# A change to a kernel

A Trainium2 kernel in raw Bass. Each change is traced through the code before it is run; then its result is given, and at the end why.

## The inputs

From the reference program:

~~~python
D_MODEL = 2048
BATCH = 1
SEQ = 256
DEPTH = 1
HEAD_DIM = 128
N_MIX_HEADS = D_MODEL // HEAD_DIM
A_HEADS = N_MIX_HEADS // 4
B_HEADS = (N_MIX_HEADS - A_HEADS) // 2
C_HEADS = N_MIX_HEADS - A_HEADS - B_HEADS
A_DK = HEAD_DIM
A_DV = HEAD_DIM
A_W = A_HEADS * A_DK
B_W = B_HEADS * HEAD_DIM
C_W = C_HEADS * HEAD_DIM
MIX_W = A_W + B_W + C_W
IN_SPLITS = [A_W, A_W, A_W, A_W, B_W, B_W, B_W, B_HEADS, C_W, C_W, C_W]
IN_COLS = sum(IN_SPLITS)
A_CHUNK = 64
B_Q_BLOCK = 128
C_BLOCK = 256
C_TOPK = 3
C_Q_BLOCK = 64
D_FF = 5632
CONV_W = 3
PLE_DIM = 256
EPS = 1e-6
TINY = 1e-30
NEG = -1e30
MIX_WIDTH = D_MODEL
BLOCK = 128
SWA_HEADS = 16
SWA_KV_HEADS = 2
SWA_HEAD_DIM = 64
SWA_GROUP = SWA_HEADS // SWA_KV_HEADS
WINDOW = 128
REL_BUCKETS = 32
REL_MAX_DIST = 128
MLA_HEADS = 8
MLA_Q_RANK = 384
MLA_KV_RANK = 128
MLA_NOPE_DIM = 128
MLA_ROPE_DIM = 64
MLA_V_DIM = 128
MLA_QK_DIM = MLA_NOPE_DIM + MLA_ROPE_DIM
ROPE_THETA = 10000.0
D_FF_2 = 4 * D_MODEL
OFF_SWA_Q = 0
def setup_inputs(seed=0):
    out = dict(first_inputs(seed))
    for name, value in second_inputs(seed + 1).items():
        if name != "x":
            out[name + "_2"] = value
    return out
def setup_inputs(seed=0):
    import zlib
    import numpy as np
    out = dict(_drawn_inputs(seed))
    spreads = {}
    factors = {'attn_norm': 3.946,
     'fox_bf': 4.395,
     'hgrn_onorm': 8.0,
     'fox_qnorm': 8.0,
     'fox_knorm': 8.0,
     'moba_qnorm': 8.0,
     'moba_knorm': 8.0,
     'ffn_norm': 4.233,
     'conv_b': 8.0,
     'ple_norm': 64.0,
     'b_mod_2': 5.096,
     'attn_norm_g_2': 8.0,
     'swa_sinks_2': 200.0,
     'rel_bias_2': 12.301,
     'mla_q_norm_g_2': 31.587,
     'mla_kv_norm_g_2': 38.469,
     'mlp_norm_g_2': 22.836,
     'final_norm_g_2': 21.845}
    for name, (base, spread) in spreads.items():
        noise = np.random.default_rng([zlib.crc32(name.encode()), seed]).standard_normal(out[name].shape)
        drawn = base * np.exp(spread * noise) if base else spread * noise
        out[name] = __import__('jax').numpy.asarray(drawn.astype(out[name].dtype))
    for name, factor in factors.items():
        out[name] = (out[name] * factor).astype(out[name].dtype)
    return out
~~~

## The kernel

This version passes the check below. Parts that the changes do not touch are left out, as marked.

~~~python
from contextlib import ExitStack
import numpy as np
import concourse.bass as bass
from concourse import mybir
F32 = mybir.dt.float32
F32R = mybir.dt.float32r
ACT = mybir.ActivationFunctionType
ALU = mybir.AluOpType
AX = mybir.AxisListType
P = 128
T = 256
DM = 2048
# ... lines 13 to 20 left out
SWA_H, SWA_D, SWA_KV = 16, 64, 2
MLA_H, MLA_N, MLA_R = 8, 128, 64
MLA_QR, MLA_KVR = 384, 128
# ... lines 24 to 26 left out
SLOPES = [float(np.float32(2.0) ** np.float32(-8.0 * (i + 1) / C_H)) for i in range(C_H)]
# ... lines 28 to 35 left out
U_IN2 = 15
# ... lines 37 to 39 left out
UNITS = U_A + U_B + U_C + 2 * U_OUT + U_FFN1 + U_PLEP + U_PLEG + U_IN2 + U_UQ + U_UKV + 2 * U_OUT + U_FFN2
# ... lines 41 to 62 left out
        before = dict(self.n)
# ... lines 64 to 75 left out
def timed(*events):
    return stages(*[n for _, n in sorted(events, key=lambda e: e[0])])
HA = timed((H_EXP, "exp_nf"), (H_EXP, "lb_exp"), (H_LN, "ln"), (H_SIGQ, "sig_q"), (H_V + 1, "vtok"),
           *[(H_LV + H_STEP * n + 1, f"exp{m}") for n, m in enumerate(LVL + [128])], (H_GATE, "sig_g"),
           (H_END, "at01"), (H_END + 1, "sq"), (H_END + 2, "rms"))
HV = timed((H_EXP, "lb_d"), (H_LNIN, "ln_in"), (H_SCAN, "w_free_q"), (H_SILUQ, "silu_q"),
           *[(H_LV + H_STEP * n + d, f"{w}{m}") for n, m in enumerate(LVL + [128]) for d, w in ((0, "dec"), (1, "kq"))],
           (H_GATE + 1, "silu_g"), (H_END + 2, "rstd"), (H_END + 4, "done"))
HP = timed((H_V, "vT"), *[(H_LV + H_STEP * n, f"lvl{m}") for n, m in enumerate([0] + LVL + [128])],
           (H_END + 1, "o"), (H_END + 2, "var"), (H_END + 4, "rstd"))
def build(nc, a):
    ctx = ExitStack()
    with ctx:
        base = [16512]
        def at(name, shape, off_kb, dt=F32):
            return nc.alloc_sbuf_tensor_at(name, shape, dt, offset=base[0] + int(off_kb * 1024))
        def sem(name):
            return ctx.enter_context(nc.semaphore(name))
        raw = at("raw", [P, RAW, 2048], 0)
        wh = at("wh", [P, HS, 1024], 32, F32R)
        wl = at("wl", [P, HS, 1024], 48, F32R)
        modraw = at("modraw", [P, MOD_SLOTS, 1024], 64)
        cb = at("cb", [P, 2048], 72)
        tbias = at("tbias", [P, SWA_H, T], 112)
        x = at("x", [P, KB, T], 80)
        xs = at("xs", [P, KB, 2, T], 96, F32R)
        mix = at("mix", [P, KB, T], 128)
        xc = at("xc", [P, KB // 2, 2, T], 128, F32R)
        rstd_a = at("rstd_a", [P, T], 143)
        tk_a = at("tk_a", [P, 3, T], 140)
        xm = at("xm", [P, KB // 2, 2, T], 144, F32R)
        cum = at("cum", [P, A_H, T], 132)
        gsig = at("gsig", [P, A_H, T], 128)
        sec = at("sec", [P, 37, T], 144)
        xd = at("xd", [P, KB, 2, T + 2], 148, F32R)
        sec2 = at("sec2", [P, U_IN2 + 1, T], 96)
        lat = at("lat", [P, 28, T], 148)
        xlat = at("xlat", [P, 4, 2, T], 136, F32R)
        S0, S1 = 0, 19
        ident = at("ident", [P, P], 181)
        ones = at("ones", [P, P], 181.5)
        dist = at("dist", [P, T], 182)
        causal = at("causal", [P, T], 183)
        par = at("par", [P, NPAR], 184)
        mod = at("mod", [P, 6 * KB], 185.75)
        modp = at("modp", [P, NMOD], 186.25)
        gmod = at("gmod", [P, 2 * KB], 187)
        small = at("small", [P, 64], 187.125)
        stat = lambda J, n: small[:, 8 * (J % 3) + 2 * n:8 * (J % 3) + 2 * n + 2]
        fqt = small[:, 24:24 + 2 * B_H]
        gsc = at("gsc", [P, 2], 187.375)
        T0 = 187.5
        sq = at("sq", [P, 2, 4, T], T0)
        rstd = at("rstd", [P, T + 2], T0 + 9)
        yn = at("yn", [P, 4, T], T0 + 10.25)
        tb = at("tb", [P, 2, T + 2], T0 + 14.5)
        tk = at("tk", [P, 2, T], T0 + 10)
        pin = at("pin", [P, 2, T], T0 + 12)
        crow = at("crow", [KB, P], T0 + 14)
        cexp = at("cexp", [KB, P], T0 + 14.5)
        sqs = at("sqs", [P, 4, T], T0 + 15)
        kk = at("kk", [P, A_H, T], T0)
        kq = at("kq", [P, A_H, T], T0 + 4)
        atd = at("atd", [P, 2, 512], T0 + 8)
        at01 = at("at01", [P, 512], T0 + 12)
        vtok = at("vtok", [P, 2, 512], T0 + 14)
        hmask = at("hmask", [P, 8, P], 128 + 8)
        prob = at("prob", [P, 3, 3 * P], T0)
        probT = at("probT", [P, 2, 3 * P], T0 + 4.5)
        vt = at("vt", [P, 2, 8 * P], T0 + 9)
        gtmp = at("gtmp", [B_H, T], T0 + 17)
        fsum = at("fsum", [B_H, T], T0 + 17)
        fkey = at("fkey", [P, T], T0 + 18, F32R)
        hsq = at("hsq", [P, 2, 512], T0)
        hrs = at("hrs", [P, T], T0 + 4)
        hpair = at("hpair", [P, T], T0 + 5, F32R)
        strip = at("strip", [P, 2 * B_H - 1 + P], T0 + 19)
        apair = at("apair", [P, T], T0 + 1, F32R)
        pick = at("pick", [P, 2 * B_H], T0 + 19.625, F32R)
        hsq4 = at("hsq4", [P, 4, T], 136)
        hvr = at("hvr", [P, 2, T], 142)
        cossin = at("cossin", [P, 2, T], T0 + 17)
        perm = at("perm", [P, 2 * P + MLA_R // 2], T0 + 19)
        rtmp = at("rtmp", [P, 2, T], T0 + 3)
        relb = at("relb", [REL + 1, SWA_H], 180.5)
        oneh = at("oneh", [REL + 1, 384], T0 + 12)
        rrow = at("rrow", [SWA_H, 384], T0 + 13.5)
        up = at("up", [P, 2, T], 144)
        yf = at("yf", [P, 2, T], 146)
        hs = at("hs", [P, CH, 2, T], 148, F32R)
        hs2 = [at("hs2a", [P, CH, 2, T], 128, F32R), at("hs2b", [P, CH, 2, T], 64, F32R)]
        y = at("y", [P, KB, T], 96)
        rcol = small[:, 24:26]
        rstd_b = at("rstd_b", [P, T + 2], 146)
        px = at("px", [P, 2, 2, T], 148 + 2 * CH_LAST, F32R)
        hg = at("hg", [P, 2, T + 2], 164)
        cv = at("cv", [P, 2, T], 166.25)
        gel = at("gel", [P, CH, T], 168.25)
        tap_col = lambda n, j, i: par[:, COLS["conv"][0] + 4 * (CH * n + j) + i:COLS["conv"][0] + 4 * (CH * n + j) + i + 1]
        PS = [ctx.enter_context(nc.psum_tensor(f"ps{i}", [P, 512], F32)) for i in range(8)]
        rel_dram = nc.dram_tensor("rel_rows", [SWA_H, 384], F32, kind="Internal").ap()
        c_dram = nc.dram_tensor("c_silu", [KB, P], F32, kind="Internal").ap()
        s_raw = [sem(f"raw_loaded{i}") for i in range(RAW)]
        s_round, s_split, s_used, s_evac = map(sem, ("hi_rounded", "lo_ready", "half_used", "block_taken"))
        s_modl = [sem(f"mod_loaded{i}") for i in range(MOD_SLOTS)]
        s_modu, s_mod = sem("mod_used"), sem("mod_ready")
        s_dch = sem("dve_chain")
        s_par, s_p, s_c, s_hm, s_cs, s_cact = map(sem, (
            "params_loaded", "p_loaded", "c_loaded", "hmask_loaded", "cossin_loaded", "c_exp_ready"))
        s_crow, s_cw, s_cb = map(sem, ("c_silu_ready", "c_silu_written", "c_spread"))
        s_x = [sem(f"x_loaded{g}") for g in range(4)]
        s_w0, s_const = sem("first_half_loaded"), sem("constants_loaded")
        s_hc, s_scl, s_tap = sem("low_half_copied"), sem("block_scaled"), sem("last_tap_ready")
        s_ones = sem("ones_ready")
        s_sqr = sem("squares_merged")
        s_w2 = sem("third_half_loaded")
        s_pick, s_fT, s_fq = sem("selectors_ready"), sem("gate_sums_transposed"), sem("gate_sums_by_query")
        s_sh = sem("shift_split")
        s_ch, s_cl = sem("latent_hi_ready"), sem("latent_pair_ready")
        s_sq, s_sqh, s_sqs, s_ssq, s_rms, s_yn, s_yh, s_xs = map(sem, (
            "squares_ready", "squares_halved", "squares_added", "square_sums", "rms_ready", "normed",
            "x_hi_ready", "x_pair_ready"))
        s_ha, s_hv, s_hp = map(sem, ("hgrn_act", "hgrn_dve", "hgrn_pe"))
        s_hsq, s_hss, s_hrms, s_hr, s_hb, s_hn, s_qk = map(sem, (
            "head_squares", "head_square_sums", "head_rms", "head_rstd", "head_rstd_spread",
            "head_normed", "qk_ready"))
        s_vT, s_vt, s_fa, s_fv = map(sem, ("v_transposed", "v_tokens", "gate_act", "gate_dve"))
        s_sc, s_lg, s_nm, s_ex, s_pr, s_tr, s_pt, s_pv, s_oe = map(sem, (
            "scores_ready", "scores_taken", "neg_max_ready", "exp_ready", "probs_ready",
            "probs_transposed", "probsT_copied", "pv_ready", "out_taken"))
        s_rl, s_rp, s_rr, s_rw, s_rb = map(sem, (
            "rel_loaded", "rel_rows_psum", "rel_rows_sbuf", "rel_rows_written", "bias_loaded"))
        s_pm, s_kvr = map(sem, ("rope_swapped", "rope_done"))
        s_conv, s_gel, s_hy, s_hh, s_h = map(sem, ("conv_ready", "gelu_ready", "h_ready", "h_hi_ready", "h_pair_ready"))
        s_ps, s_pled = map(sem, ("ple_sigmoid", "ple_added"))
        s_lsq, s_rcol, s_rrow, s_yx = map(sem, ("last_squares", "root_by_token", "root_spread", "x_weighted"))
        s_fin, s_out = map(sem, ("final_ready", "out_stored"))
        block = ctx.enter_context(nc.Block())
        cols = lambda name: par[:, COLS[name][0]:COLS[name][0] + COLS[name][1]]
        col = lambda name, k=0: par[:, COLS[name][0] + k:COLS[name][0] + k + 1]
        SH1, SC1, G1, SH2, SC2, G2 = (mod[:, KB * i:KB * (i + 1)] for i in range(6))
        GAIN = {**{n: cols(n) for n in ("attn", "ffn", "ple")}, "attn2": gmod[:, 0:KB], "mlp2": gmod[:, KB:2 * KB]}
        FIRST = {}
        u0 = b0 = 0
        for name, nu, nb in (("A", U_A, 16), ("B", U_B, 19), ("C", U_C, 18), ("out", U_OUT, 16), ("outb", U_OUT, 16),
                             ("ffn1", U_FFN1 - KB // 4, 2 * (D_FF // P) + KB * NC1), ("plep", U_PLEP, 8),
                             ("down1", KB // 4, KB), ("pleg", U_PLEG, 16),
                             ("in2", U_IN2, U_IN2), ("uq", U_UQ, 6), ("ukv", U_UKV, 8),
                             ("out2", U_OUT, 16), ("out2b", U_OUT, 16), ("ffn2", U_FFN2, NC2 * (CH + KB))):
            FIRST[name] = (u0, b0)
            u0 += nu
            b0 += nb
        FIRST["end"] = (u0, b0)
        assert u0 == UNITS
        J_FOX, J_MOBA, J_SWA, J_MLA = 0, B_H, B_H + C_H, B_H + C_H + SWA_H
        J_END = J_MLA + MLA_H
        N_ATTN, N_FFN, N_PLE, N_ATTN2, N_MLP2, N_FINAL = range(6)
        XS = {}
        n = 0
        for name, k in (("attn", 16), ("mix", 16), ("ffn", 16), ("p", 2), ("ple", 16), ("attn2", 16),
                        ("mix2", 16), ("mlp2", 16), ("mlp2n", 16)):
            XS[name] = n
            n += k
        RSTD = {n: rstd_a if n == N_ATTN else rstd_b if n == N_ATTN2 else rstd for n in range(6)}
        def gemm_blocks(kind, h):
            if kind == "full":
                return [(0, [(t, 8 * h + t) for t in range(8)], h == 0, h == 1)]
            if kind == "eight":
                return [(h, [(t, t) for t in range(8)], True, True)]
            if kind == "quad":
                return [(2 * h + b, [(4 * b + k, k) for k in range(4)], True, True) for b in range(2)]
            raise ValueError(kind)
        NBLK = {"full": 1, "eight": 2, "quad": 4}
        XPAIR = [xs[:, k, :, :] for k in range(KB)]
        XFFN = XPAIR[0:8] + [xc[:, k, :, :] for k in range(8)]
        XP = [px[:, k, :, :] for k in range(2)]
        XD = [xd[:, k, :, :] for k in range(KB)]
        XOF = {"attn": XPAIR, "ffn": XFFN, "ple": XPAIR, "attn2": XD, "mlp2": XD}
        SPLIT_COLS = {U_A + U_B - 1: (32, 64), FIRST["in2"][0] + U_IN2 - 1: (64, P)}
        XLAT = [xlat[:, k, :, :] for k in range(4)]
        XMIX = {"out": [xm[:, k, :, :] for k in range(KB // 2)] + XPAIR[8:16], "out2": XPAIR[8:16] + XPAIR[0:8]}
        SCALED = {"B": U_A, "C": U_A + U_B, "out": U_A + U_B + U_C,
                  "pleg": U_A + U_B + U_C + 2 * (D_FF // P)}
        SCALED["in2"] = SCALED["pleg"] + U_PLEG
        SCALED["ffn2"] = SCALED["in2"] + U_IN2
        hpairs = lambda buf, n=CH: [buf[:, j, :, :] for j in range(n)]
        EARLY_SUMS = 2
        FIRST_BLOCKS, ENTRY_SUMS = 4, {5: (0, 1), 6: (2,), 7: (3,)}
        MOD_UNIT = 5
        JOB_LAG = 3
        LEVELS = LVL + [128]
        FOX_V, FOX_J, MOBA_N = 8, 13, 2 * U_C - 8
# ... lines 268 to 274 stand in the diff
        summed_to = lambda n, i=0: sqs[:, n % 2, :] if n else sqs[:, i, :]
        MERGES = lambda n: 3 * (n - 1) if n else 0
        def share(n, i, first, end):
            i, m = i - first, end - first
            return range(n * i // m, n * (i + 1) // m) if 0 <= i < m else ()
        normed_in = lambda u: share(KB, u, 3, 14)
        LATE_MODS = 18
# ... lines 282 to 288 stand in the diff
        qt = lambda t: slice(t * P, (t + 1) * P)
        into = lambda j: strip[:, 2 * B_H - 1 - j:2 * B_H - 1 - j + P]
        spread = lambda j: pick[:, j:j + 1].to_broadcast([P, P])
        low_rows = lambda n: slice(32, 32 + n)
        part = lambda t: slice(P * t, P * (2 * t + 1))
        keys = lambda t: P * (t + 1)
        def fox_job(h):
            return dict(scores=lambda t: [(sec[:, S0 + h, qt(t)], sec[:, S0 + B_H + h, 0:keys(t)]),
                                          (spread(h), fkey[:, 0:keys(t)])],
                        bias=causal, scale=1.0, slope=None, sink=None, row=lambda t: fqt[:, B_H * t + h:B_H * t + h + 1],
                        v=[vt[:, q, h * P:(h + 1) * P] for q in range(2)], rows=slice(0, P), out=mix[:, A_H + h, :])
        def moba_job(h):
# ... lines 301 to 307 stand in the diff
        FIRST_KEY = KEY_HALVES.index(1)
        VALUES_IN = sum(LATENT_BANKS[:KEY_HALVES.index(1, FIRST_KEY + 1) + 1])
        _dst = [iter([lat[:, o + q:o + q + 2, :].rearrange("p a t -> p (a t)") for o, n in parts for q in range(0, n, 2)])
# ... lines 311 to 317 stand in the diff
            return dict(scores=lambda t: [(sec2[:, SWA_Q[h // 2], qt(t)], sec2[:, SWA_K[h % 2], 0:keys(t)])],
                        bias=tbias[:, h, ::-1], scale=SWA_D ** -0.5, slope=None, sink=col("sink", h),
                        v=[vt[:, 0, qt(q)] for q in range(2)], rows=r, out=mix[r, h // 2, :])
        def mla_job(h):
            return dict(scores=lambda t: [(lat[:, QN + h, qt(t)], lat[:, KN + h, 0:keys(t)]),
                                          (lat[:, QR + h // 2, qt(t)], sec2[:, KR_HALF[h % 2], 0:keys(t)])],
                        bias=causal, scale=(MLA_N + MLA_R) ** -0.5, slope=None, sink=None,
                        v=[vt[:, q, h * P:(h + 1) * P] for q in range(2)], rows=slice(0, P), out=mix[:, 8 + h, :])
        @block.sync
        def _(sp):
            def load_x(g):
                sp.dma_start(x[:, 4 * g:4 * g + 4, :], a["x"][:, 4 * g:4 * g + 4, :]).then_inc(s_x[g], 16)
            sp.dma_start(par[:, :], a["par"]).then_inc(s_par, 16)
            load_x(0)
            sp.dma_start(raw[:, 0, 0:1024], a["w"][0, :, 0:1024]).then_inc(s_w0, 16)
            load_x(1)
            sp.dma_start(raw[:, 0, 1024:2048], a["w"][0, :, 1024:2048]).then_inc(s_raw[0], 16)
            sp.dma_start(raw[:, 1, 0:1024], a["w"][1, :, 0:1024]).then_inc(s_w2, 16)
            sp.dma_start(raw[:, 1, 1024:2048], a["w"][1, :, 1024:2048]).then_inc(s_raw[1], 16)
            load_x(2)
            load_x(3)
            for u in range(2, RAW):
                sp.dma_start(raw[:, u, :], a["w"][u, :, :]).then_inc(s_raw[u], 16)
            for dst, src in ((ident[:, :], a["ident"]), (dist[:, :], a["dist"]), (causal[:, :], a["causal"])):
                sp.dma_start(dst, src).then_inc(s_const, 16)
            sp.dma_start(hmask[:, :, :], a["hmask"]).then_inc(s_hm, 16)
            rounds, rest = divmod(UNITS - RAW, RAW)
            with sp.Fori(0, rounds) as i:
                for r in range(RAW):
                    sp.wait_ge(s_split, i * (2 * RAW) + 2 * r + 2)
                    sp.dma_start(raw[:, r:r + 1, :],
                                 a["w"][bass.ds(i * RAW + (RAW + r), 1), :, :].rearrange("a p n -> p a n")
                                 ).then_inc(s_raw[r], 16)
            for r in range(rest):
                u = RAW * (rounds + 1) + r
                sp.wait_ge(s_split, 2 * (u - RAW) + 2)
                sp.dma_start(raw[:, r, :], a["w"][u, :, :]).then_inc(s_raw[r], 16)
            for q in range(4):
                sp.wait_ge(s_fin, q + 1)
                sp.dma_start(a["out"][:, 4 * q:4 * q + 4, :], y[:, 4 * q:4 * q + 4, :]).then_inc(s_out, 16)
            sp.wait_ge(s_out, 64)
        @block.gpsimd
        def _(pool):
            pool.dma_start(crow[:, :], a["c"]).then_inc(s_c, 16)
            pool.wait_ge(s_raw[1], 16)
            for n in range(MOD_SLOTS):
                pool.dma_start(modraw[:, n, :], a["wmod"][n, :, :]).then_inc(s_modl[n], 16)
            pool.wait_ge(s_crow, 1)
            pool.dma_start(c_dram, crow[:, :]).then_inc(s_cw, 16)
            pool.wait_ge(s_cw, 16)
            pool.dma_start(cb[:, :], bass.AP(tensor=c_dram.tensor, offset=0, ap=[[0, P], [1, KB * P]])).then_inc(s_cb, 16)
            with pool.Fori(0, POOL_MODS // MOD_SLOTS - 1) as i:
                for n in range(MOD_SLOTS):
                    pool.wait_ge(s_modu, i * MOD_SLOTS + n + 1)
                    pool.dma_start(modraw[:, n:n + 1, :],
                                   a["wmod"][bass.ds(i * MOD_SLOTS + (MOD_SLOTS + n), 1), :, :]
                                   .rearrange("a p n -> p a n")).then_inc(s_modl[n], 16)
            def mod_loads(m0, m1):
                for m in range(m0, m1):
                    pool.wait_ge(s_modu, m - MOD_SLOTS + 1)
                    pool.dma_start(modraw[:, m % MOD_SLOTS, :], a["wmod"][m, :, :]).then_inc(s_modl[m % MOD_SLOTS], 16)
            pool.wait_ge(s_xs, XS["p"] + 2)
            pool.dma_start(relb[:, :], a["rel"]).then_inc(s_rl, 16)
            pool.dma_start(oneh[:, :], a["oneh"]).then_inc(s_rl, 16)
            mod_loads(POOL_MODS, POOL_MODS + MOD_SLOTS)
            pool.wait_ge(s_rr, 1)
            pool.dma_start(rel_dram, rrow[:, :]).then_inc(s_rw, 16)
            pool.wait_ge(s_rw, 16)
            pool.wait_ge(s_used, 2 * FIRST["in2"][0])
            for g in range(4):
                src = bass.AP(tensor=rel_dram.tensor, offset=g * 4 * 384, ap=[[1, P], [384, 4], [1, T]])
                pool.dma_start(tbias[:, 4 * g:4 * g + 4, :], src).then_inc(s_rb, 16)
            mod_loads(POOL_MODS + MOD_SLOTS, POOL_MODS + 2 * MOD_SLOTS)
            pool.wait_ge(s_ssq, SUMS(N_ATTN2 + 1))
            pool.dma_start(cossin[:, :, :], a["cossin"]).then_inc(s_cs, 16)
            pool.dma_start(perm[:, :], a["perm"]).then_inc(s_cs, 16)
            mod_loads(POOL_MODS + 2 * MOD_SLOTS, NMOD)
        @block.tensor
        def _(pe):
            c = Counts(pe, h=0, b=0, hp=0)
            def unit(kind, src, xwait=None, between=None, joined=False, split=False):
                for half in range(2):
# ... lines 400 to 404 left out
                    for bi, tiles, first, last in gemm_blocks(kind, half):
# ... lines 406 to 408 left out
                        for n, (t, k) in enumerate(tiles):
# ... lines 410 to 412 left out
                            s, e = first and n == 0, last and n == len(tiles) - 1
# ... lines 414 to 659 left out
            def pleg(i):
                if i == REL_AT:
                    pe.wait_ge(s_rl, 32)
                    nc.tensor.matmul(PS[5][0:SWA_H, 0:384], relb[:, :], oneh[:, :], start=True, stop=True).then_inc(s_rp, 1)
# ... lines 664 to 667 left out
            def swa(i):
                if i == 4:
                    square_sums(N_ATTN2)
                if i == VT_AT:
                    pe.wait_ge(s_rr, 1)
                    pe.wait_ge(s_evac, FIRST["in2"][1] + SWA_V + 1)
                    for t in range(2):
                        m = nc.tensor.transpose(PS[7][:, qt(t)], sec2[:, SWA_V, qt(t)], ident[:, :])
                    m.then_inc(s_vT, 1)
                if i == LAT + 1:
                    pe.wait_ge(s_hsq, 13)
                    pe.wait_ge(s_oe, J_SWA + SWA_EARLY - JOB_LAG)
# ... lines 680 to 683 left out
                for j in swa_steps(i):
                    if j == JOB_LAG:
                        pe.wait_ge(s_vt, 7)
                    if j == SWA_EARLY:
                        pe.wait_ge(s_hrms, 4)
                    if j % 2 == 0 and j < SWA_H:
                        pe.wait_ge(s_evac, FIRST["in2"][1] + SWA_Q[j // 2] + 1)
                    job_step(J_SWA, swa_job, SWA_H, j)
            pe.wait_ge(s_sh, 2)
            for u in range(U_IN2):
                unit("full", XD, XS["attn2"] if u == 0 else None, lambda q: swa(2 * u + q), True, u == KR)
            pe.wait_ge(s_cl, 3)
            for n in range(2 * (U_UQ + U_UKV)):
                swa(2 * U_IN2 + n)
                r = n - ROPE_AT
# ... lines 699 to 730 left out
            def mla(i):
# ... lines 732 to 736 left out
                if i < MLA_H // 2:
                    v_transposes(7, lat[:, VN:VN + MLA_H, :], i)
# ... lines 739 to 771 left out
        def _(act):
# ... lines 773 to 1116 left out
            def rel_rows(i):
                if i == REL_AT + 1:
                    act.wait_ge(s_rp, 1)
                    nc.scalar.activation(rrow[:, :], PS[5][0:SWA_H, 0:384], ACT.Copy).then_inc(s_rr, 1)
# ... lines 1121 to 1130 left out
            def in2_bias(j):
                if j != SWA_K[0]:
# ... lines 1133 to 1135 left out
                for r, k in zip(KEY_ROWS, SWA_K):
                    m = nc.scalar.activation(sec2[r, k, :], tb[r, j % 2, 0:T], ACT.Identity, bias=tb[r, j % 2, T:T + 1])
                m.then_inc(s_evac, 1)
            def swa(i):
                if i == VT_AT + 1:
                    act.wait_ge(s_vT, 7)
                    nc.scalar.activation(vt[:, 0, 0:T], PS[7][:, 0:T], ACT.Copy).then_inc(s_vt, 1)
                if i == LAT + 1:
# ... lines 1144 to 1147 left out
                for k in (0, 1, 2) if i == LAT + 5 else (3,) if i == LAT + 6 else ():
                    act.wait_ge(s_qk, 2 + k // 3)
                    nc.scalar.activation(XLAT[k][:, 0, :], sec2[:, CQ + k, :], ACT.Copy).then_inc(s_ch, 1)
                for j in swa_steps(i):
                    job_step(J_SWA, swa_job, SWA_H, j)
                    k, r = divmod(j - JOB_LAG, 2)
# ... lines 1154 to 1156 left out
                if i == LAT:
                    root_table()
                if i == LAT - 1:
                    act.wait_ge(s_evac, FIRST["in2"][1] + CKV + 1)
                    nc.scalar.activation(hsq4[:, :, :], sec2[:, CQ:CQ + 4, :], ACT.Square).then_inc(s_hsq, 1)
            for u in range(U_IN2):
                step((lambda: squares(N_ATTN2, 3), root_table, lambda: root(N_ATTN2))[u] if u < 3 else lambda: in2_bias(u - 1),
                     lambda q: swa(2 * u + q), late=(lambda: (in2_bias(0), in2_bias(1))) if u == 2 else None)
            for n in range(len(LATENT_BANKS)):
                rnd(c.n["h"] + LOOK)
                if n == 0:
                    in2_bias(U_IN2 - 1)
                else:
                    latent_take(n - 1)
                swa(2 * U_IN2 + n)
# ... lines 1172 to 1232 left out
        def _(dve):
# ... lines 1234 to 1759 left out
            def swa(i):
                if i == 1:
                    square_adds(N_ATTN2, 3)
                if i == 4:
                    link(nc.vector.memset(rstd_b[:, T:T + 2], 1.0))
                    rms_ready(N_ATTN2)
                    link(nc.vector.memset(sec2[KEY_ROWS[1], SWA_K[0], :], 0.0),
                         nc.vector.memset(sec2[KEY_ROWS[0], SWA_K[1], :], 0.0))
                    dve.wait_ge(s_rw, 16)
                for k in range(2):
                    if i == LAT + 2 + k:
                        dve.wait_ge(s_hrms, 3 + k)
                        link(nc.vector.reciprocal(hvr[:, k, :], hvr[:, k, :]))
                    if i == LAT + 4 + k:
                        for j in (3,) if k else range(3):
                            g = cols("kvn") if k else cols("qn")[:, j:j + 1]
                            b = sec2[:, CQ + j, :]
# ... lines 1777 to 1779 left out
                    if i == LAT + 6 + k:
                        for j in (3,) if k else range(3):
                            dve.wait_ge(s_ch, j + 1)
                            nc.vector.tensor_tensor(XLAT[j][:, 1, :], sec2[:, CQ + j, :], XLAT[j][:, 0, :].bitcast(F32),
                                                    ALU.subtract).then_inc(s_cl, 1)
                for j in swa_steps(i - 1):
                    k, r = divmod(j - JOB_LAG, 2)
# ... lines 1787 to 1790 left out
            def swa_jobs(i):
                for j in swa_steps(i):
                    if j == 0:
                        dve.wait_ge(s_rb, 64)
                    job_step(J_SWA, swa_job, SWA_H, j)
            fulls(U_IN2, lambda j: take_rstd("in2", j, rstd_b), between=swa, late=2, jobs=swa_jobs)
# ... lines 1797 to 1801 left out
            def rope(r):
                if 0 <= r < len(ROPE):
# ... lines 1804 to 1809 left out
                    m1 = nc.vector.tensor_tensor(rtmp[:, 0, :], PS[4 + r % 2][:, 0:T], cossin[:, 1, :], ALU.mult)
                    link(m1, nc.vector.tensor_tensor(rtmp[:, 1, :], b if r else PS[4][:, T:2 * T], cossin[:, 0, :], ALU.mult))
                    if r:
                        nc.vector.tensor_tensor(b, rtmp[:, 0, :], rtmp[:, 1, :], ALU.add).then_inc(s_kvr, 1)
                    else:
                        for rows, k in zip(KEY_ROWS, KR_HALF):
                            nc.vector.tensor_tensor(sec2[rows, k, :], rtmp[rows, 0, :], rtmp[rows, 1, :], ALU.add)
                        nc.vector.memset(sec2[KEY_ROWS[1], KR, :], 0.0).then_inc(s_kvr, 1)
            for n in range(len(LATENT_BANKS)):
                half((lambda: latent_take(n - 1)) if n else None, after=lambda: (swa(2 * U_IN2 + n), rope(n - ROPE_AT)),
                     pre=lambda: swa_jobs(2 * U_IN2 + n))
# ... lines 1821 to 1856 left out
                if n == CH:
                    dve.wait_ge(s_modu, NMOD)
                    mod_parts(5, 6)
                if n >= 3:
                    h_lo(hs2[(n - 1) // CH], (n - 1) % CH)
                normed_lo(normed_in(n - 1))
            for n in range(2 * CH):
                half((lambda: relu_in(n - 1)) if n > 2 else None, after=lambda: first_half(n))
                half((lambda: (relu_in(0), relu_in(1))) if n == 2 else None, after=lambda: second_half(n))
            def ffn2_body(first):
                for q in range(2):
                    downs(lambda: relu2(CH - 1) if q or not first else first(),
                          lo_first=lambda: h_lo(hs2[1 - q], CH - 1), gate=G2)
                    units(CH, relu2, first=last_down(G2), h_lo_of=lambda j: h_lo(hs2[q], j))
            ffn2_body(lambda: relu_in(2 * CH - 1))
            for _ in range(NC2 // 2 - 2):
                ffn2_body(None)
            downs(lambda: relu2(CH - 1), lo_first=lambda: h_lo(hs2[1], CH - 1), gate=G2)
            downs(last_down(G2), gate=G2, each=lambda i: early_adds(N_FINAL, i, SQ_EIGHT + 1, 4))
            tail(last_down(G2))
            dve.wait_ge(s_rms, N_FINAL + 1)
            nc.vector.reciprocal(rcol, rcol).then_inc(s_rcol, 1)
            dve.wait_ge(s_rrow, 1)
            for g in range(4):
                dve.wait_ge(s_yx, 4 * g + 4)
                b = y[:, 4 * g:4 * g + 4, :]
                nc.vector.tensor_tensor(b, b, PS[6][:, 0:T].unsqueeze(1).to_broadcast([P, 4, T]), ALU.mult).then_inc(s_fin, 1)
_OUT = "out_0_dram"
def kernel(**inputs):
    import concourse.bacc as bacc
    from concourse.bass_utils import run_bass_kernel_spmd as run
    i = {k: np.asarray(v) for k, v in inputs.items()}
    f32 = np.float32
    def feature_major(m):
        return np.ascontiguousarray(m.T.reshape(-1, P, m.shape[0]).transpose(1, 0, 2))
    def tiles(m):
        k, n = m.shape
        return m.reshape(k // P, P, n // P, P).transpose(2, 1, 0, 3)
    w = np.zeros((UNITS, P, 2, 8, P), f32)
    at = [0]
    def put(t, per_half):
        b, _, k, _ = t.shape
        if per_half == 0:
            w[at[0]:at[0] + b] = t.reshape(b, P, 2, 8, P)
            at[0] += b
        else:
            t = t.reshape(b // (2 * per_half), 2, per_half, P, k, P).transpose(0, 3, 1, 2, 4, 5)
            n = t.shape[0]
            w[at[0]:at[0] + n, :, :, 0:per_half * k] = t.reshape(n, P, 2, per_half * k, P)
            at[0] += n
    def row_halves_apart(n):
        t = w[0:n].transpose(2, 0, 1, 3, 4).copy()
        w[0:n] = t.reshape(n, 2, P, 8, P).transpose(0, 2, 1, 3, 4)
    w_in = i["w_in"][0]
    a_w, b_w, c_w = A_H * HD, B_H * HD, C_H * HD
    o = 4 * a_w + 3 * b_w
    put(tiles(w_in[:, a_w:2 * a_w]), 0)
    row_halves_apart(A_H)
    put(tiles(w_in[:, 0:a_w]), 0)
    put(tiles(w_in[:, 2 * a_w:o]), 0)
    gate_cols = np.zeros((DM, P), f32)
    gate_cols[:, 0:B_H] = gate_cols[:, 32:32 + B_H] = w_in[:, o:o + B_H]
    put(tiles(gate_cols), 0)
    put(tiles(w_in[:, o + B_H:o + B_H + 3 * c_w]), 0)
    for k in (0, KB // 2):
        put(tiles(i["w_out"][0])[:, :, k:k + KB // 2, :], 1)
    gate, up, down = (i[k][0] for k in ("w_gate", "w_up", "w_down"))
    n = CH * P
    for c in range(NC1 + 1):
        put(tiles(gate[:, c * n:(c + 1) * n]), 0)
        if c:
            put(tiles(down[(c - 1) * n:c * n, :]), 1)
        put(tiles(up[:, c * n:(c + 1) * n]), 0)
    put(tiles(i["w_ple_proj"][0]), 4)
    put(tiles(down[NC1 * n:, :]), 2)
    put(tiles(i["w_ple_gate"][0]), 0)
    w2 = i["w_in_2"][0]
    q, kv = SWA_H * SWA_D, SWA_D
    kr = q + 2 * SWA_KV * kv + MLA_QR + MLA_KVR
    lat = q + 2 * SWA_KV * kv
# ... lines 1937 to 1944 stand in the diff
    put(tiles(np.concatenate([ukv[:, :, MLA_N:].reshape(MLA_KVR, -1), ukv[:, :, :MLA_N].reshape(MLA_KVR, -1)], axis=1)), 4)
    first = at[0] - U_UQ - U_UKV
    halves = w[first:at[0]].transpose(0, 2, 1, 3, 4).reshape(-1, P, 8, P).copy()
    turn = [iter(range(0, 2 * U_UQ)), iter(range(2 * U_UQ, 2 * (U_UQ + U_UKV)))]
    for h, key in enumerate(KEY_HALVES):
        w[first + h // 2, :, h % 2] = halves[next(turn[key])]
    w_out2 = np.concatenate([i["w_out_2"][0][swa_cols], i["w_out_2"][0][q:]], axis=0)
    for k in (0, KB // 2):
        put(tiles(w_out2)[:, :, k:k + KB // 2, :], 1)
    ff1, ff2 = i["w_ff1_2"][0], i["w_ff2_2"][0]
    for c in range(NC2 + 2):
        if c >= 2:
            put(tiles(ff2[(c - 2) * n:(c - 1) * n, :]), 1)
        if c < NC2:
            put(tiles(ff1[:, c * n:(c + 1) * n]), 0)
    assert at[0] == UNITS
    par = np.zeros((P, NPAR), f32)
    def param(name, v):
        o, k = COLS[name]
        par[:, o:o + k] = v.reshape(k, P).T
    for name, key in (("attn", "attn_norm"), ("ffn", "ffn_norm"), ("ple", "ple_norm"), ("attn2", "attn_norm_g_2"),
                      ("mlp2", "mlp_norm_g_2"), ("final", "final_norm_g_2"), ("fq", "fox_qnorm"), ("fk", "fox_knorm"),
                      ("mq", "moba_qnorm"), ("mk", "moba_knorm"), ("onorm", "hgrn_onorm"), ("lb", "lb_logits"),
                      ("qn", "mla_q_norm_g_2"), ("kvn", "mla_kv_norm_g_2"), ("bmod", "b_mod_2")):
        param(name, i[key])
    par[0:B_H, COLS["bf"][0]] = i["fox_bf"][0]
    par[:, COLS["eps"][0]] = EPS
    par[:, COLS["sink"][0]:COLS["sink"][0] + SWA_H] = i["swa_sinks_2"].reshape(-1)[order]
    taps = np.concatenate([i["conv_w"][0], i["conv_b"]], axis=0).reshape(4, -1, P)
    par[:, COLS["conv"][0]:] = taps.transpose(2, 1, 0).reshape(P, -1)
    p_, j_ = np.arange(P)[:, None], np.arange(T)[None, :]
    seen = j_ <= P + p_
    dist = np.where(seen, -(P + p_ - j_), -1e33).astype(f32)
    causal = np.where(seen, 0.0, NEG).astype(f32)
    s_, t_ = np.arange(P)[:, None], np.arange(P)[None, :]
    hmask = np.stack([s_ == t_] + [(s_ // (2 * m) == t_ // (2 * m)) & (s_ // m % 2 == 0) & (t_ // m % 2 == 1)
                                   for m in LVL], axis=1).astype(f32)
    d = 2 * P - 1 - np.arange(3 * P)
    ok = (d >= 0) & (d < P)
    nf = np.maximum(d, 1).astype(f32)
    far = REL // 2 + (np.log(nf / f32(REL // 2)) / f32(np.log(P / (REL // 2))) * f32(REL // 2)).astype(np.int32)
    bucket = np.where(ok, np.where(d < REL // 2, d, np.minimum(far, REL - 1)), REL)
    oneh = (np.arange(REL + 1)[:, None] == bucket[None, :]).astype(f32)
    rel = np.concatenate([i["rel_bias_2"][:, order], np.full((1, SWA_H), NEG, f32)], axis=0)
    half = MLA_R // 2
    freq = f32(10000.0) ** (-np.arange(half, dtype=f32) / f32(half))
    ang = (np.arange(T, dtype=f32)[None, :] * freq[:, None])[np.arange(P) % half]
    sign = np.where(np.arange(P) % MLA_R < half, -1.0, 1.0).astype(f32)[:, None]
    cossin = np.stack([np.cos(ang), sign * np.sin(ang)], axis=1).astype(f32)
    swap = np.where(np.arange(P) % MLA_R < half, np.arange(P) + half, np.arange(P) - half)
    perm = (np.arange(P)[:, None] == swap[None, :]).astype(f32)
    folded = (np.arange(P)[:, None] % MLA_R == np.arange(P + half)[None, :] % MLA_R).astype(f32)
    perm = np.concatenate([perm, folded], axis=1)
    arrays = {
        "w": w.reshape(UNITS, P, 2048),
        "wmod": np.ascontiguousarray(i["w_mod_2"][0].T).reshape(6 * KB, P, 2, 1024).transpose(0, 2, 1, 3).reshape(NMOD, P, 1024),
        "x": feature_major(i["x"][0]), "p": feature_major(i["p"][0, 0]),
        "c": i["c_2"].reshape(KB, P),
        "par": par, "ident": np.eye(P, dtype=f32), "dist": dist, "causal": causal, "hmask": hmask,
        "rel": rel, "oneh": np.concatenate([oneh[:, 382::-1], oneh[:, 383:]], axis=1), "cossin": cossin, "perm": perm,
    }
    nc = bacc.Bacc("TRN2", target_bir_lowering=False, num_devices=1)
    aps = {}
    for name, v in arrays.items():
        arrays[name] = v = np.ascontiguousarray(v)
        aps[name] = nc.dram_tensor(f"in_{name}", v.shape, mybir.dt.from_np(v.dtype), kind="ExternalInput").ap()
    aps["out"] = nc.dram_tensor(_OUT, (P, KB, T), F32, kind="ExternalOutput").ap()
    build(nc, aps)
    r = run(nc, [{f"in_{k}": v for k, v in arrays.items()}], core_ids=[0])
    got = r.results[0][_OUT]
    return got.transpose(2, 1, 0).reshape(1, T, DM)
~~~

## The check

Each version is built for the chip and then run in the instruction-level simulator with its race detector on. The run must end, and the outputs must be finite and agree with the reference within bounds. A version can fail by a data race, a semaphore race, a deadlock, NaN or inf, wrong values, a read of memory that it has not written, or a refusal by the build. The simulator fills memory that was never written with NaN and refuses most reads of bytes that still belong to an earlier tile. The race detector takes semaphore waits and drains, with what follows from them, as order. Queue order serves between TensorE's matmuls and transposes, except in the row-tile case below; on another engine it does not order a compute instruction's write after an earlier compute instruction's read, whatever the distance. It also counts as data races, when nothing orders them, two engines on one PSUM bank and 32-partition quadrant, reads included; two matmuls from different row tiles of one tiling mode into one bank and quadrant; and two Pool instructions in which different Q7 cores both read or both write the same 16 partitions, the cores being counted from each operand's start partition. A wait on an engine's compute instruction covers its earlier compute instructions. Most reads of SBUF or PSUM bytes last written under another tensor's name are refused, padding included.

## Change 1, to the kernel above

~~~diff
--- before.py
+++ after.py
@@ -268,7 +268,7 @@
         MOBA_V = {30: 0, 34: 1}
         MIX_AT = 29
         MOBA_J = 1
-        REL_AT, VT_AT, LAT, SWA_EARLY, SWA_J = 24, 8, 19, 6, 9
+        REL_AT, VT_AT, LAT, SWA_EARLY = 24, 8, 21, 8
         MLA_J = 2
         SQ_EIGHT, SQ_QUAD, SQ_PLE = 5, 3, 10
         SUMS = lambda n: n + 3 if n else 0
@@ -282,7 +282,7 @@
         POOL_MODS = NMOD - LATE_MODS
         fox_steps = lambda i: share(B_H + JOB_LAG, i, FOX_J, MOBA_N)
         moba_steps = lambda i: share(C_H + JOB_LAG, i, MOBA_J, 2 * U_OUT - 1)
-        SWA_STEP = [SWA_J + 2 * s if s < SWA_EARLY else LAT + 2 + s - SWA_EARLY for s in range(SWA_H + JOB_LAG)]
+        SWA_STEP = [9, 10, 12, 13, 15, 16, 18, 19, 24, 25, 27, 28, 30, 31, 33, 34, 35, 36, 37]
         swa_steps = lambda i: [s for s, at_half in enumerate(SWA_STEP) if at_half == i]
         mla_steps = lambda i: share(MLA_H + JOB_LAG, i, MLA_J, 2 * U_OUT - 1)
         out_taken = lambda steps, i: [j - JOB_LAG for j in steps(i) if j >= JOB_LAG]
@@ -301,7 +301,7 @@
             return dict(scores=lambda t: [(sec[:, S1 + h, qt(t)], sec[:, S1 + C_H + h, 0:keys(t)])],
                         bias=dist, scale=None, slope=SLOPES[h], sink=None,
                         v=[vt[:, q, h * P:(h + 1) * P] for q in range(2)], rows=slice(0, P), out=mix[:, A_H + B_H + h, :])
-        SWA_V, SWA_K, SWA_Q, CQ, CKV, KR = 0, (1, U_IN2), (2, 3, 4, 9, 10, 11, 12, 13), 5, 8, 14
+        SWA_V, SWA_K, SWA_Q, CQ, CKV, KR = 0, (1, U_IN2), (2, 3, 4, 5, 10, 11, 12, 13), 6, 9, 14
         KR_HALF, KEY_ROWS = (KR, U_IN2), (slice(0, MLA_R), slice(MLA_R, P))
         QN, QR, KN, VN = 0, 8, 12, 20
         LATENT_BANKS = [2 if key else 1 for key in KEY_HALVES]
@@ -311,7 +311,7 @@
                 for parts in (((QR, 4), (QN, 8)), ((VN, 8), (KN, 8)))]
         LATENT_DST = [[next(_dst[key]) for _ in range(1 + key)] for key in KEY_HALVES]
         ROPE = [sec2[:, KR, :]] + [lat[:, QR + q, :] for q in range(4)]
-        ROPE_AT = 2
+        ROPE_AT = 5
         def swa_job(h):
             r = slice(SWA_D * (h % 2), SWA_D * (h % 2) + SWA_D)
             assert SWA_KV == 2 and 2 * SWA_D == P
@@ -1937,8 +1937,8 @@
     order = [g * (SWA_H // SWA_KV) + j for j in range(SWA_H // SWA_KV) for g in range(SWA_KV)]
     swa_cols = np.concatenate([np.arange(h * SWA_D, (h + 1) * SWA_D) for h in order])
     w2q = w2[:, swa_cols]
-    put(tiles(np.concatenate([w2[:, q + SWA_KV * kv:lat], w2[:, q:q + SWA_KV * kv], w2q[:, 0:3 * P], w2[:, lat:kr],
-                              w2q[:, 3 * P:q], w2[:, kr:], w2[:, kr:]], axis=1)), 0)
+    put(tiles(np.concatenate([w2[:, q + SWA_KV * kv:lat], w2[:, q:q + SWA_KV * kv], w2q[:, 0:4 * P], w2[:, lat:kr],
+                              w2q[:, 4 * P:q], w2[:, kr:], w2[:, kr:]], axis=1)), 0)
     uq = i["w_uq_2"][0].reshape(MLA_QR, MLA_H, MLA_N + MLA_R)
     put(tiles(np.concatenate([uq[:, :, MLA_N:].reshape(MLA_QR, -1), uq[:, :, :MLA_N].reshape(MLA_QR, -1)], axis=1)), 2)
     ukv = i["w_ukv_2"][0].reshape(MLA_KVR, MLA_H, MLA_N + HD)
~~~

### Trace

1. The hunks, in order:
 - `LAT` goes 19→21 and `SWA_EARLY` 6→8; `SWA_J` goes. This touches the latent-norm halves, `s_hsq`, `s_hrms`, `s_oe`.
 - `SWA_STEP` becomes a literal of 19 entries (`SWA_H + JOB_LAG` = 19). It times `prob`, `probT`, `stat`, `mix`.
 - `SWA_Q`, `CQ`, `CKV`: query block 5 is new, latents move to 6..9. This touches `sec2` slots.
 - `ROPE_AT` goes 2→5: `rtmp`, `PS[4]`, `PS[5]`, `s_pm`, `s_kvr`.
 - Host packing of the second input weight.

2. Host order. V is block 0, K block 1, `w2q[:, 0:4 * P]` is 2..5, `lat:kr` (384+128 columns) is 6..9, `w2q[:, 4 * P:q]` is 10..13, the doubled rotary key is 14. This matches `SWA_Q`, `CQ` = 6, `CKV` = 9, `KR` = 14. Closed.

3. Are queries evacuated before scores? Block u ends in half 2u+1, and `in2_bias(u - 1)` runs in unit u. Even jobs 0,2,4,6 run at halves 9,12,15,18 with blocks 2,3,4,5, whose matmuls end at halves 5,7,9,11. Jobs 8,10,12,14 run at 24,27,30,33 with blocks 10..13, ending at 21,23,25,27. No wait points forward. `if j == JOB_LAG: pe.wait_ge(s_vt, 7)` falls at half 13; the V copy is at `VT_AT + 1` = 9. Closed.

4. Latent norm. ACT at `LAT - 1` = 20 waits for block 9; `in2_bias(9)` is issued in unit 10 before `swa(20)`. PE at 22 waits for `s_oe` = `J_SWA` + 5. Steps 0..7 are finished by half 19, so outputs 0..4 are produced: five. Job 8 at 24 waits for `s_hrms` 4, with the sums issued at 22. XLAT is filled at halves 26..28, before the half-30 `pe.wait_ge(s_cl, 3)`. The bank of the sums is in left-out lines; the printed counts agree.

5. Length of the tail. `uq` has 12 blocks, two per half: 3 units. `ukv` has 16, four per half: 2 units. So n runs 0..9 and i 30..39. The last step, j=18, is at 37, and rope r=0..4 runs at i=35..39. All five ropes and all 19 steps are reached.

6. Does rope meet live attention buffers? In KB: `prob` is `T0`..`T0+4.5`, and `prob[2]` is `T0+3`..`T0+4.5`. `probT` starts at `T0+4.5`; `probT[:,0,:]` is `T0+4.5`..`T0+6`. `rtmp = at("rtmp", [P, 2, T], T0 + 3)` is 2 KB, `T0+3`..`T0+5`. It therefore covers all of `prob[2]` and the first 512 bytes of `probT[:,0,:]`, which is `part(0)`, columns 0..127.

7. Which job owns them? `J_SWA` = 6+6 = 12, so job 14 is J=26: 26%3=2 and 26%2=0. Job 15 is J=27: slots 0 and 1, clear of `rtmp`. The indexing of `prob` and `probT` is left out; the modulus 3 is that of `stat`, and two `probT` slots suggest parity.

8. When is job 14 finished? The wait for V tokens at j=`JOB_LAG` places PV of job j-3 in step j. PV of job 14 is in step 17.
 - Old: step 17 was at 19+2+17-6 = 32, and rope 0 at 30+2 = 32. PE calls `swa(2 * U_IN2 + n)` before `r = n - ROPE_AT`, so PV(14) preceded the rope matmul on PE. Assuming the left-out DVE wait is for that matmul, it also covered PV(14).
 - New: `SWA_STEP[16]` = 35, `SWA_STEP[17]` = 36, `SWA_STEP[18]` = 37. Rope 0 is at 30+5 = 35, in the half of step 16. PV(14) is issued at half 36, after the PE rope matmul of half 35.

9. Does a wait still protect the bytes? The DVE write `tensor_tensor(rtmp[:, 1, :], ...)` of rope 0 needs the half-35 PE result. That covers transposes and PV only through step 16, i.e. PV(13). PV(14) lies later in the PE queue, so nothing in that signal covers its read of `probT`. DVE issues `swa(2 * U_IN2 + n), rope(n - ROPE_AT)` in one `after`, and that `swa` only looks at `swa_steps(i - 1)`, step 15. Suspicion stands: `rtmp` is written while the transposed probabilities of job 14 are pending or live.

10. Form of the failure. Step 16 copies job 14's transposes into `probT`; the copying engine is in left-out lines. If ACT copies, DVE's `rtmp` write is unordered with that copy and with PV(14). If DVE copies, PV(14) on PE may start once `s_pt` arrives, with DVE still to write `rtmp`. A PE wait in step 17 on a later DVE increment would order it, but then PV would read bytes last written as `rtmp`. A race is the likelier first report.

11. Remaining: `rope` banks `PS[4 + r % 2]` also meet one attention step earlier; their attention use is left out. `vt[:, 0]` stays until PV(15) at 37, before `mla`. `mix[r, h // 2]` ends at 136 KB, below XLAT.

12. Ranking: host layout, evacuation and latent timing hold. The fault is rope 0 moving from step 17 to step 16, over `probT` slot 0 of job 14. Forecast: a data race between the DVE write of `rtmp` and the copy or PE read of `probT`, with a refused stale read as second possibility.

Verdict before the run: it fails with a data race (chance of passing: 17 in 100).

### Result

The version failed with a data race.

~~~text
RaceCondition: Single-core race (core 0)
WRITE(probT_95) without proper synchronization with prior op WRITE(rtmp_110) which is DVE instruction #2137, but this WRITE is only synchronized with DVE instructions through #2134.
Prior Instruction I-23371 : DVE TensorTensor out=[dt.float32@rtmp_110_set+256:[[512, 128], [1, 256]]] in=[dt.float32@ps4_set+256:[[512, 128], [1, 256]], dt.float32@cossin_108_set:[[512, 128], [1, 256]]] op=AluOpType.mult  update:S[dve_chain]++1
Current Instruction I-18006 : ACT Activation wait:S[pv_ready]>=25 out=[dt.float32@probT_95_set:[[768, 128], [1, 384]]] in=[dt.float32@ps6_set:[[512, 128], [1, 384]], 0, 1, 0] func=ActivationFunctionType.Copy  update:S[probsT_copied]++1
~~~

## Trying a fix

Steps 8 to 10 found it. In the message, `dve_chain` instruction #2137 is rope 0's write of `rtmp[:, 1, :]`; the `probT` write, waiting for `pv_ready>=25`, is ACT's copy for job 14, J=26. DVE is covered only to #2134. Step 17 must share half 35.

~~~diff
--- before.py
+++ after.py
@@ -283,5 +283,5 @@
         fox_steps = lambda i: share(B_H + JOB_LAG, i, FOX_J, MOBA_N)
         moba_steps = lambda i: share(C_H + JOB_LAG, i, MOBA_J, 2 * U_OUT - 1)
-        SWA_STEP = [9, 10, 12, 13, 15, 16, 18, 19, 24, 25, 27, 28, 30, 31, 33, 34, 35, 36, 37]
+        SWA_STEP = [9, 10, 12, 13, 15, 16, 18, 19, 24, 25, 27, 28, 30, 31, 32, 33, 34, 35, 36]
         swa_steps = lambda i: [s for s, at_half in enumerate(SWA_STEP) if at_half == i]
         mla_steps = lambda i: share(MLA_H + JOB_LAG, i, MLA_J, 2 * U_OUT - 1)
~~~

Steps 14 to 18 move to halves 32 to 36. PV of job 14 then precedes rope 0's matmul in half 35, as in the version that passed, and job 15 uses `probT` slot 1, clear of `rtmp`. The list keeps 19 entries, all five ropes fit by half 39, and block 13 ends at half 27. The remaining risk is a left-out wait or bank shared with the latent halves, but consecutive steps beside them already worked before. Chance of passing: 82 in 100.

The patched version passed the check.

The run confirms that step 17 in half 35 clears the race; it was not run on a chip. The patch cures the fault. "Step 17 must share half 35" is too strong: an earlier half, or moving `rtmp` off the shared bytes, would also do. That PV(14) then precedes the rope matmul rests on left-out lines. It gives up the spare half between steps 13 and 14 and keeps the rest of change 1.

## Why change 1 failed

The deciding rule comes from the message: two engines' writes to the same bytes need an order between them, made by waits or drains and what follows from them. Before change 1, step 17 with PV(14) shared half 32 with rope 0 and came ahead of it on PE. As far as the left-out waits can be inferred, PV(14) waited for ACT's copy, and rope 0's `rtmp[:, 1, :]` write waited for a PE matmul behind PV(14). Change 1 put that matmul ahead of PV(14), so the chain no longer reached the copy. On a chip either value could be destroyed, `rtmp` before its add or `probT` before PV; the Trainium skill's architecture page calls unsynced concurrent access a real hazard.

The trace in hindsight. The cause was reached. Steps 6 to 10 decided it and hold. The message settles what step 10 left open: ACT does the copying. It also supports the parity guess of step 7.

Steps 7 to 9 rested on left-out lines: the slot indexing, the place of PV in a step and the DVE wait before rope. So did the bank in step 4 and the doubt about `PS[4]` and `PS[5]` in step 11. The patched version keeps the latent and rope halves, moves only the last five attention steps one half earlier, and met no conflict there. The race against PV(14) and the stale read of step 10 were reported by no run.

To carry over. When a schedule change moves one phase relative to another, list the scratch buffers that share bytes between them and check, for the last jobs, that waits or drains, with what follows from them, still order the final copy and read before the new phase's first write to those bytes, or else order the old phase's writes after the new phase's last use of them.
